# A change to a kernel

A Trainium2 kernel in raw Bass. Each change is traced through the code before it is run; then its result is given, and at the end why.

## The inputs

From the reference program:

~~~python
D_MODEL = 1024
BATCH = 1
SEQ = 512
DEPTH = 1
PLE_DIM = 256
HEAD_DIM = 64
D_CONF = 3 * D_MODEL // 8
D_SHORT = 3 * D_MODEL // 8
D_POOL = D_MODEL - D_CONF - D_SHORT
D_IN = 2 * D_CONF + 3 * D_SHORT + D_POOL
IN_SPLITS = tuple(int(v) for v in np.cumsum([D_CONF, D_CONF, D_SHORT, D_SHORT, D_SHORT]))
CONF_KERNEL = 31
SHORT_KERNEL = 3
POOL_WINDOWS = (2, 4, 8, 16)
N_POOL_GROUPS = len(POOL_WINDOWS)
POOL_GROUP = D_POOL // N_POOL_GROUPS
N_EXPERTS = 32
TOP_K = 4
D_EXPERT = D_MODEL
SWIGLU_LIMIT = 7.0
SWIGLU_ALPHA = 1.702
MOE_BLOCK = 128
LN_EPS = 1e-5
DEEPNORM_ALPHA = float((2 * DEPTH) ** 0.25)
DEEPNORM_BETA = float((8 * DEPTH) ** -0.25)
ATTN_WIDTH = D_MODEL // 2
ATTN_HEADS = 8
ATTN_HEAD_DIM = ATTN_WIDTH // ATTN_HEADS
DILATED_PAIRS = ((128, 1), (512, 4), (2048, 16))
ATTN_BLOCK = 128
ROPE_THETA = 10000.0
HGRN_WIDTH = D_MODEL - ATTN_WIDTH
HGRN_EXPAND = 128
HGRN_HEADS = HGRN_WIDTH // HGRN_EXPAND
HGRN_CHUNK = 16
NORM_EPS = 1e-6
def setup_inputs(seed=0):
    out = dict(first_inputs(seed))
    for name, value in second_inputs(seed + 1).items():
        if name != "x":
            out[name + "_2"] = value
    return out
def setup_inputs(seed=0):
    import zlib
    import numpy as np
    out = dict(_drawn_inputs(seed))
    spreads = {}
    factors = {'conv_a_b': 2.698,
     'ln_a_b': 3.908,
     'router_b': 2.71,
     'b_gate_up': 7.932,
     'b_down': 5.238,
     'norm1_w_2': 4.296,
     'hgrn_norm_w_2': 6.846,
     'norm2_w_2': 13.47,
     'final_norm_w_2': 7.444}
    for name, (base, spread) in spreads.items():
        noise = np.random.default_rng([zlib.crc32(name.encode()), seed]).standard_normal(out[name].shape)
        drawn = base * np.exp(spread * noise) if base else spread * noise
        out[name] = __import__('jax').numpy.asarray(drawn.astype(out[name].dtype))
    for name, factor in factors.items():
        out[name] = (out[name] * factor).astype(out[name].dtype)
    return out
~~~

## The kernel

This version passes the check below. Parts that the changes do not touch are left out, as marked.

~~~python
from contextlib import ExitStack
import numpy as np
import concourse.bass as bass
from concourse import mybir
ALU = mybir.AluOpType
ACT = mybir.ActivationFunctionType
AX = mybir.AxisListType
F32 = mybir.dt.float32
F32R = mybir.dt.float32r
I32 = mybir.dt.int32
U32 = mybir.dt.uint32
P = 128
S = 512
# ... lines 14 to 22 left out
E = 32
# ... lines 24 to 30 left out
CAP = 96
BLOCKS = (S * TOPK + E * (CAP - 1)) // CAP
TABLE = BLOCKS + 4
LEAST_BLOCKS = -(-S * TOPK // CAP)
MAX_PER_EXPERT = -(-S // CAP)
META = 64
NB_META = 57
META_T = META - 1
META_LAST = META - 2
CHUNKS = 2
ROUNDS = 3
GU_PIECES = 8
PIECES = 12
ORDER = [0, 1, 10, 11, 2, 3, 4, 5, 6, 7, 8, 9]
PLACE = [ORDER.index(i) for i in range(PIECES)]
# ... lines 46 to 66 left out
CH = 4096
# ... lines 68 to 83 left out
for _name, _n in (("conv_a_w", NC_T * CONV_A), ("conv_a_b", NC_T), ("ln_a_g", NC_T), ("ln_a_b", NC_T),
                  ("conv_b_w", NC_T * CONV_B), ("pool_scale", 2), ("ln1_g", KT), ("ln1_b", KT),
                  ("norm1", KT), ("norm2", KT), ("hg_norm", HG_HEADS), ("lb", 2 * HG_HEADS),
                  ("eps", 2), ("expert", 1)):
# ... lines 88 to 99 left out
    def wait(self, but=0):
        self.eng.wait_ge(self.sem, self.base + self.n - but)
def build(nc, a):
    ctx = ExitStack()
    with ctx:
# ... lines 105 to 109 left out
        with ExitStack() as alias:
            ring_r = [alias.enter_context(nc.sbuf_tensor(f"ring_r{n}", [P, w], F32R)) for n, w in enumerate(parts)]
# ... lines 112 to 124 left out
        meta = sb("meta", [1, META], I32)
# ... lines 126 to 131 left out
        def ring_at(at, n, of=None):
# ... lines 133 to 141 left out
        before = cst[:, 2 * P:3 * P]
        xT = v(0, KT * S).rearrange("p (k t) -> p k t", k=KT)
        x_hi = ring_at(5 * CH, KT * S, ring_r).rearrange("p (k t) -> p k t", k=KT)
        x_lo = ring_at(4 * CH, KT * S, ring_r).rearrange("p (k t) -> p k t", k=KT)
# ... lines 146 to 158 left out
        AV, AG, CG, BV, BG, PL = [0, 2, 4], [1, 3, 5], [6, 8, 10], [7, 9, 11], [14, 15, 16], [12, 13]
# ... lines 160 to 187 left out
        bias_row = v(4096, 4 * 512)[CAP:CAP + 1, :]
# ... lines 189 to 198 left out
        raw_w = [ring_at(n * HW, HW) for n in range(PIECES)]
        w_lo = [ring_at(n * HW, HW, ring_r) for n in range(PIECES)]
# ... lines 201 to 252 left out
        on = c2[:, 2 * S:6 * S].rearrange("p (j c) -> p j c", j=TT)
# ... lines 254 to 277 left out
        names = """xT_in consts_in xtok_in start_in ln_rows_in late_in table_zeroed h_out scattered y_out z_ready z_evac
# ... lines 279 to 282 left out
            idx_kept tok_kept rows_in bias_in bias_spread seeded hi_done lo_done used gate_done
            sig_done act_ready xt_ready x_hi x_lo turned act_hi act_lo y_copied row_sel_ready sums_ready c2_in s2_ready x2_ready ss_ready
            un_ready unT_ready uT_done_a uT_done_v p_ready p_evac hsig_ready rot_done fK_ready lv_ready lv_upd
            lv_copied asum_ready p_evac_v vt_ready vt_evac o_ready o_evac ostd_ready on_ready oT_ready
            hmix_ready sc_ready sc_done e2_ready pn_ready pt_ready pt_evac pv_ready pv_evac o2_ready h3_ready
            u2T_hi u2T_lo f_ready fs_ready f_evac fhi_done flo_done kt_hi kt_lo fd_ready
            out_ready out_written pool_waited dve_steps pool_steps moe_dve lb_ready
             q_ready""".split()
        s = {n: sem(n) for n in names}
        chunk_in = [sem(f"chunk_in{n}") for n in range(RING)]
        raw_in = [sem(f"raw_in{n}") for n in range(PIECES)]
        sum_in = [sem(f"sum_in{n}") for n in range(TT)]
        swap_in = [sem(f"swap_in{n}") for n in range(2)]
        pre_used = {3: ("z_ready", 4), 4: ("z_ready", 8), 5: ("z_ready", 8), 6: ("z_ready", 12), 7: ("z_ready", 17),
                    8: ("z_ready", 17), 9: ("mix_ready", 2 * TT)}
        post_used = [("p_ready", 2 * (h + 1)) for h in range(10)] + [("vt_ready", 4)]
        assert len(post_used) == HALVES - RING2
        def chunk_cols(n):
            return {4: KT * P, 9: 2 * D}.get(n, CH)
        def chunk(eng, n):
            q = PRE_SLOT[n]
            eng.wait_ge(chunk_in[q], 16 * PRE_SLOT[0:n + 1].count(q))
            return slot(q)
        def after(b, s):
            return b * PIECES + (s + 1)
        def landed(eng, b, s):
            i = ORDER[s]
            eng.wait_ge(raw_in[i], b * 16 if i >= 10 else b * 16 + 16)
        def pair(first, s):
            return {1: 2, 4: 3, 5: 1}.get(s, s % PAIRS) if first else s % PAIRS
        def counted(edge, s):
            return 3 if edge and s in (1, 2) else 1
        def at_cols(h, q, t, n):
            if t == q * P:
                at = (h * TT + q) * P
            else:
                at = HG_HEADS * S + h * (AT_HEAD - S) + AT_ROW[q] - q * P + t - (q + 1) * P
            return AT[:, at:at + n]
        def half_in(eng, h):
            q = h % RING2
            eng.wait_ge(chunk_in[q], 16 * (PRE_SLOT.count(q) + h // RING2 + 1))
        def out_rows(eng, n):
            q = 2 - n
            eng.wait_ge(chunk_in[q], 16 * (PRE_SLOT.count(q) + len(range(q, HALVES, RING2)) + 1))
            return slot(q).rearrange("p (k c) -> p k c", k=KT)
        def bdn_bank(g):
            return bank[3] if g == 6 else bank[5 * (g % 2)]
        def xt_bank(b, q):
            return bank[6 + q] if isinstance(b, int) and b == 0 else bank[4 + q]
        def ffn_used(f):
            return 2 * f + 2 if f < FFN_T else 2 * FFN_T + (f - FFN_T) + 1
        block = ctx.enter_context(nc.Block())
        @block.sync
        def _(sp):
            x_rows = a["xT"].rearrange("p (k t) -> p k t", k=KT)
            sp.dma_start(xT[:, 0:2, :], x_rows[:, 0:2, :]).then_inc(s["start_in"], 16)
            sp.dma_start(slot(0)[:, 0:CH // 4], a["wd"][0, :, 0:CH // 4]).then_inc(s["start_in"], 16)
            sp.dma_start(xT[:, 2:KT, :], x_rows[:, 2:KT, :]).then_inc(s["xT_in"], 16)
            sp.dma_start(slot(0)[:, CH // 4:CH // 2], a["wd"][0, :, CH // 4:CH // 2]).then_inc(s["xT_in"], 16)
            sp.dma_start(slot(0)[:, CH // 2:CH], a["wd"][0, :, CH // 2:CH]).then_inc(chunk_in[0], 16)
            for n in range(1, PRE):
                if n == 2:
                    sp.wait_ge(s["consts_in"], 16 * 9)
                if n in pre_used:
                    sp.wait_ge(s[pre_used[n][0]], pre_used[n][1])
                sp.dma_start(slot(PRE_SLOT[n])[:, 0:chunk_cols(n)], a["wd"][n, :, 0:chunk_cols(n)])\
                  .then_inc(chunk_in[PRE_SLOT[n]], 16)
            sp.wait_ge(s["meta_ready"], 3)
            T = sp.value_load(meta[0:1, META_T:META_T + 1], min_val=LEAST_BLOCKS, max_val=BLOCKS)
# ... lines 352 to 360 stand in the diff
                    elif i == 6:
                        sp.wait_ge(s["plep_ready"], 2 * TT)
                    elif i == 7:
                        sp.wait_ge(s["bdn_ready"], 2 * TT)
                    elif i == 8:
# ... lines 366 to 371 stand in the diff
            sp.dma_start(rowvec[:, D:2 * D], a["rows"][3:4, :].broadcast_to([P, D])).then_inc(s["ln_rows_in"], 16)
            def more_loads(b):
                with sp.If(b[0] < T):
                    block_loads(b[0], False)
                    if b[1:]:
                        more_loads(b[1:])
            with sp.Fori(1, BLOCKS, ROUNDS) as b:
                more_loads([b + q for q in range(ROUNDS)])
            for n in range(HALVES):
                if n < RING2:
                    sp.wait_ge(s["used"], last * PIECES + (PLACE[2 * n + 1] + 1))
                else:
                    sp.wait_ge(s[post_used[n - RING2][0]], post_used[n - RING2][1])
                sp.dma_start(p_raw[n % RING2], a["wp"][n]).then_inc(chunk_in[n % RING2], 16)
                if n == 1:
                    sp.wait_ge(s["y_out"], last * 16)
                    for i in range(TT):
                        sp.dma_start(acc[:, i, :], sum_dram[i * P:(i + 1) * P, :]).then_inc(sum_in[i], 16)
                if n == 2:
                    sp.wait_ge(s["used"], last * PIECES + (PLACE[7] + 1))
                    sp.dma_start(token_row[0:CAP, :], a["tokens"].broadcast_to([CAP, S])).then_inc(s["late_in"], 16)
                    sp.dma_start(c2[:, S:4 * S], a["c2"]).then_inc(s["c2_in"], 16)
                    sp.dma_start(lmask, a["lmask"].rearrange("p (l s) -> p l s", l=8)).then_inc(s["c2_in"], 16)
            for n in range(2):
                sp.wait_ge(s["vt_ready"], 4 + 4 * n)
                sp.dma_start(slot(2 - n), a["wo"][n]).then_inc(chunk_in[2 - n], 16)
            for f in range(FFN_HALVES):
                if f == 0:
                    sp.wait_ge(s["vt_ready"], 8)
                elif f == 2:
                    sp.wait_ge(s["sc_done"], HEADS * TT)
                    sp.wait_ge(s["oT_ready"], TT)
                elif f >= FRAW:
                    sp.wait_ge(s["flo_done"], HALVES + WO_PARTS + f - FRAW + 1)
                sp.dma_start(fraw_w[f % FRAW], a["wf"][f]).then_inc(chunk_in[3 + f % FRAW], 16)
                if f == 2 * FRAW:
                    sp.wait_ge(s["o2_ready"], 2 * TT)
                    sp.dma_start(rowvec[:, 0:D], a["rows"][4:5, :].broadcast_to([P, D])).then_inc(s["ln_rows_in"], 16)
            for i in range(TT - 1):
                sp.wait_ge(s["out_ready"], i + 1)
                sp.dma_start(a["out"][i * P:(i + 1) * P, :], outt[:, i, :]).then_inc(s["out_written"], 16)
            for n in range(2):
                part = slice(n * 512, (n + 1) * 512)
                sp.wait_ge(s["out_ready"], TT + n)
                sp.dma_start(a["out"][(TT - 1) * P:TT * P, part], outt[:, TT - 1, part]).then_inc(s["out_written"], 16)
            sp.wait_ge(s["out_written"], 16 * (TT + 1))
        @block.gpsimd
        def _(pool):
            step = Steps(pool, s["pool_steps"])
            places_row = places[0:CAP, :, :].rearrange("p n o -> p (n o)")
            step.mark(pool.memset(upad[:, :, 0:CONV_A - 1], 0.0))
            step.mark(pool.memset(cpad[:, :, 0:CONV_B - 1], 0.0))
            step.mark(pool.memset(ppad[:, :, 0:POOL_PAD], 0.0))
            pool.memset(pwin[:, :, 0:POOL_PAD], 0.0).then_inc(s["pads_ready"], 1)
            pool.dma_start(slot_dram.rearrange("(p n) o -> p (n o)", p=CAP).bitcast(I32), a["table0"]).then_inc(s["table_zeroed"], 16)
            pool.wait_ge(s["ln_rows_in"], 32)
            for i in range(TT):
                pool.wait_ge(s["hn_ready"], TT)
                pool.tensor_tensor(acc[:, i, :], hn[:, i, :], rowvec[:, 0:D], ALU.mult).then_inc(s["h_ready"], 1)
                pool.wait_ge(s["h_ready"], 2 * i + 1)
                pool.tensor_tensor(acc[:, i, :], acc[:, i, :], rowvec[:, D:2 * D], ALU.add).then_inc(s["h_ready"], 1)
                pool.wait_ge(s["h_ready"], 2 * i + 2)
                pool.dma_start(h_dram[i * P:(i + 1) * P, :], acc[:, i, :]).then_inc(s["h_out"], 16)
            pool.wait_ge(s["table_zeroed"], 16)
            pool.wait_ge(s["dest_ready"], 1)
            for i in range(TT):
                for k in range(TOPK):
                    c = i * TOPK + k
                    pool.indirect_dma_start(slot_dram, bass.IndirectOffsetOnAxis(ap=dest[:, c:c + 1], axis=0),
                                            pairs[:, 4 * c:4 * c + 4], None).then_inc(s["scattered"], 16)
            pool.wait_ge(s["scattered"], 16 * TT * TOPK)
            pool.dma_start(places_row, slot_dram.rearrange("(p n) o -> p (n o)", p=CAP)).then_inc(s["idx_in"], 16)
            pool.wait_ge(s["idx_in"], 16)
            pool.wait_ge(s["h_out"], 16 * TT)
            pool.wait_ge(s["meta_ready"], 3)
            T = pool.value_load(meta[0:1, META_T:META_T + 1], min_val=LEAST_BLOCKS, max_val=BLOCKS)
            def wait_counted(name, value):
                pool.wait_ge(s[name], value)
                pool.sem_inc(s["pool_waited"], 1)
            def gather(b):
                pool.tensor_copy(idx_tok[0:CAP, :], places[0:CAP, bass.ds(b, 1), 1]).then_inc(s["tok_kept"], 1)
                wait_counted("tok_kept", b + 1)
# ... lines 454 to 460 stand in the diff
                pool.partition_broadcast(bias_wide, bias_row).then_inc(s["bias_spread"], 1)
            def keep_rows(b):
                pool.tensor_copy(idx_row[0:CAP, :], places[0:CAP, bass.ds(b, 1), 0]).then_inc(s["idx_kept"], 1)
                pool.tensor_copy(gate_cur[0:CAP, :], places[0:CAP, bass.ds(b, 1), 2].bitcast(F32)).then_inc(s["idx_kept"], 1)
            def rows_out(b):
                wait_counted("y_copied", b * 2 + 2)
                wait_counted("idx_kept", b * 2 + 2)
                pool.indirect_dma_start(sum_dram, bass.IndirectOffsetOnAxis(ap=idx_row[0:CAP, :], axis=0),
                                        y_sb[0:CAP, :], None, bounds_check=S + CAP - 1, compute_op=ALU.add)\
# ... lines 470 to 479 stand in the diff
                keep_rows(b)
            gather(0)
            for i in range(TT):
                if i == TT - 1:
                    pool.wait_ge(s["pleg_ready"], 2 * TT)
                    step(pool.memset(spare_cols.bitcast(F32), 0.0))
                if i == 0:
                    wait_counted("rows_in", 16)
                    spread_bias(0, True)
                pool.wait_ge(s["bdn_done"], 2 * i + 2)
                pool.dma_start(sum_dram[i * P:(i + 1) * P, :], acc[:, i, :]).then_inc(s["sum_begun"], 16)
            block_pool(0, True)
            pool.wait_ge(s["sum_begun"], 16 * TT)
            def more_pool(b):
                with pool.If(b[0] < T):
                    block_pool(b[0], False)
                    if b[1:]:
                        more_pool(b[1:])
            with pool.Fori(1, BLOCKS, ROUNDS) as b:
                more_pool([b + q for q in range(ROUNDS)])
            def head_queries(h):
                lo = (h % 2) * DH
                other = DH - lo
                if h < 2:
                    pool.wait_ge(s["rot_done"], 1 if h == 0 else 8)
                    step(pool.memset(q_only[h][other:other + DH, :], 0.0))
                else:
                    pool.wait_ge(s["sc_ready"], TT * (h - 1))
                pool.tensor_copy(q_only[h % 2][lo:lo + DH, :], qkT[lo:lo + DH, h // 2, :]).then_inc(s["q_ready"], 1)
            for h in range(HEADS):
                head_queries(h)
        @block.scalar
        def _(act):
            act.wait_ge(s["start_in"], 32)
            act.dma_start(par[:, :], a["par"]).then_inc(s["consts_in"], 16)
            act.dma_start(cst[:, :], a["cst"]).then_inc(s["consts_in"], 16)
            act.dma_start(invcnt, a["invcnt"].rearrange("p (i t) -> p i t", i=2)).then_inc(s["consts_in"], 16)
            act.dma_start(poolw[:, :, :], a["poolw"].rearrange("p (i t) -> p i t", i=2)).then_inc(s["consts_in"], 16)
            act.dma_start(rw[:, :, :], a["rw"].rearrange("p (k e) -> p k e", k=KT)).then_inc(s["consts_in"], 16)
            act.dma_start(rb[:, :], a["rb"].broadcast_to([P, E])).then_inc(s["consts_in"], 16)
            act.dma_start(eiota[:, :], a["eiota"].broadcast_to([P, E])).then_inc(s["consts_in"], 16)
            act.dma_start(pairs[:, :].bitcast(I32), a["pairs"]).then_inc(s["consts_in"], 16)
            act.dma_start(blockid[:, :], a["blockid"].broadcast_to([P, META])).then_inc(s["consts_in"], 16)
            def z_hi(c):
                chunk(act, c)
                act.activation(zw_hi[c], zw_raw[c], ACT.Copy).then_inc(s["zhi_done"], 1)
            act.wait_ge(s["xT_in"], 32)
            act.activation(x_hi[:, 0:KT // 2, :], xT[:, 0:KT // 2, :], ACT.Copy).then_inc(s["zhi_done"], 1)
            act.activation(x_hi[:, KT // 2:KT, :], xT[:, KT // 2:KT, :], ACT.Copy).then_inc(s["zhi_done"], 1)
            z_hi(1)
            for j in range(17):
                dst = ppad[:, j - PL[0], POOL_PAD:PP] if j in PL else z[:, j, :]
                if j == PL[0]:
                    act.wait_ge(s["pads_ready"], 1)
                act.wait_ge(s["z_ready"], j + 1)
                act.activation(dst, bank[j % 4][:, :], ACT.Sigmoid if j in AG else ACT.Copy).then_inc(s["z_evac"], 1)
                if j in (1, 5, 9):
                    z_hi(2 + (j - 1) // 4)
            act.dma_start(hn, a["xtok"].rearrange("p (i d) -> p i d", i=TT)).then_inc(s["xtok_in"], 16)
            for r in range(2):
                act.dma_start(rowvec[:, r * D:(r + 1) * D], a["rows"][r:r + 1, :].broadcast_to([P, D]))\
                   .then_inc(s["ln_rows_in"], 16)
            for rows in WO_ROWS:
                for n in range(2):
                    chunk(act, 5 + n)
                    act.activation(wo_hi[n][:, rows], wo_raw[n][:, rows], ACT.Copy).then_inc(s["zhi_done"], 1)
# ... lines 546 to 574 left out
                   .then_inc(s["hT_done_a"], 1)
            act.wait_ge(s["router_ready"], 1)
            act.activation(lgT[0:E, :], bank[0][0:E, :], ACT.Copy).then_inc(s["lgT_ready"], 1)
            act.wait_ge(s["e_ready"], 1)
            act.activation(gate[:, :, :], gate[:, :, :], ACT.Exp).then_inc(s["e_ready"], 1)
            def split_hi(b, s_, first=False, end=None):
                landed(act, b, s_)
                if end is not None:
                    act.wait_ge(s["used"], after(end, PIECES + s_ - 4))
                elif not first or s_ >= 8:
                    act.wait_ge(s["used"], after(b, s_ - 4))
                elif s_ == 1:
                    act.wait_ge(s["plep_ready"], 2 * TT)
                    act.wait_ge(s["ple_evac"], 6)
                elif s_ == 4:
                    act.wait_ge(s["bdn_ready"], 2 * TT)
                elif s_ == 5:
                    act.wait_ge(s["ple_evac"], 2 * TT)
                elif s_ == 6:
                    act.wait_ge(s["used"], after(0, 1))
                elif s_ == 7:
                    act.wait_ge(s["used"], after(0, 4))
                act.activation(w_hi[pair(first, s_)], raw_w[ORDER[s_]], ACT.Copy)\
                   .then_inc(s["hi_done"], counted(first or end is not None, s_))
            def ple_gate(g):
                act.wait_ge(s["pleg_ready"], g + 1)
                if g >= 4:
                    act.wait_ge(s["ple_evac"], g - 3)
                act.activation(sgate[g % 4], bank[1 + g % 2][:, :], ACT.Sigmoid)
                act.wait_ge(s["plep_ready"], g + 1)
                act.activation(pproj[g % 4], bank[3 + g % 2][:, :], ACT.Copy).then_inc(s["ple_parts"], 1)
            act.wait_ge(s["h_ready"], 2 * TT)
            act.wait_ge(s["hnT_ready"], KT)
            def gathered_hi(b):
                act.wait_ge(s["xt_ready"], b + 1)
                for q in range(2):
                    ins = act.activation(xT_hi[:, 4 * q:4 * q + 4, 0:CAP],
                                         xt_bank(b, q)[:, 0:4 * CAP].rearrange("p (k s) -> p k s", k=4), ACT.Copy)
                ins.then_inc(s["x_hi"], 1)
            for g in range(2 * TT):
                if g == 2 * TT - 1:
                    act.wait_ge(s["pleg_ready"], 2 * TT)
                    gathered_hi(0)
                ple_gate(g)
                if g == 2 * TT - 2:
                    split_hi(0, 0, True)
                if g == 2:
                    act.wait_ge(s["gT_ready"], 1)
                    act.activation(GT, bank[6][:, :], ACT.Copy).then_inc(s["GT_ready"], 1)
                if g == 0:
                    act.wait_ge(s["late_in"], 32)
                    act.activation(bdn_parts, bdn, ACT.Copy).then_inc(s["bdn_parts"], 1)
            act.wait_ge(s["meta_ready"], 3)
            T = act.value_load(meta[0:1, META_T:META_T + 1], min_val=LEAST_BLOCKS, max_val=BLOCKS)
            last = act.value_load(meta[0:1, META_LAST:META_LAST + 1], min_val=LEAST_BLOCKS - 1, max_val=BLOCKS - 1)
            def sigmoids(b, c):
                act.wait_ge(s["gate_done"], b * CHUNKS + (c + 1))
                act.activation(sig_sb[0:CAP, :], bank[2 * c][0:CAP, :], ACT.Sigmoid, scale=SW_ALPHA)\
                   .then_inc(s["sig_done"], 1)
            def turned_hi(b, c):
                act.wait_ge(s["turned"], b * CHUNKS + (c + 1))
                act.activation(actT_hi[:, 4 * c:4 * c + 4, 0:CAP],
                               bank[4 + c][:, 0:4 * CAP].rearrange("p (k s) -> p k s", k=4), ACT.Copy)\
                   .then_inc(s["act_hi"], 1)
            def seeds(b, c, first=False):
                if c == 0:
                    act.wait_ge(s["bias_spread"], b + 1)
# ... lines 642 to 648 stand in the diff
                    act.wait_ge(s["act_ready"], b * CHUNKS)
                for h in range(2):
                    q = 2 * c + h
                    ins = act.activation(bank[q][:, :], bias_wide[:, q * 512:(q + 1) * 512], ACT.Identity if h else ACT.Copy,
                                         **(dict(bias=ones[:, 0:1]) if h else {}))
                ins.then_inc(s["seeded"], 1)
            def outputs(b):
                act.wait_ge(s["used"], after(b + 1, 3))
                act.wait_ge(s["idx_kept"], b * 2 + 2)
                for n in range(2):
                    act.activation(y_sb[0:CAP, n * 512:(n + 1) * 512], bank[6 + n][0:CAP, :], ACT.Copy,
                                   scale=gate_cur[0:CAP, :]).then_inc(s["y_copied"], 1)
            def first_chunk(b, first=False):
                sigmoids(b, 0)
                split_hi(b, 9, first)
                split_hi(b, 10, first)
                turned_hi(b, 0)
                split_hi(b, 11, first)
            seeds(0, 0, True)
            for s_ in (1, 4, 5):
                split_hi(0, s_, True)
            seeds(0, 1, True)
            for s_ in range(6, 9):
                split_hi(0, s_, True)
            first_chunk(0, True)
            def half_hi(h):
                half_in(act, h)
                act.activation(p_hi[h % RING2], p_raw[h % RING2], ACT.Copy).then_inc(s["fhi_done"], 1)
            def block_act(b):
# ... lines 678 to 685 stand in the diff
                seeds(b, 1)
                for s_ in range(4, 8):
                    split_hi(b, s_)
                outputs(b - 1)
                split_hi(b, 8)
                first_chunk(b)
            def rest_act(b):
                sigmoids(last, 1)
                split_hi(b, 2, end=last)
                turned_hi(last, 1)
                split_hi(b, 3, end=last)
                half_hi(0)
                half_hi(1)
                outputs(last)
            def more_act(b):
                with act.If(b[0] < T):
                    block_act(b[0])
                    if b[1:]:
                        more_act(b[1:])
            with act.Fori(1, BLOCKS + 1, ROUNDS) as b:
                with act.If(b <= T):
                    more_act([b + q for q in range(ROUNDS)])
                    with act.If(T < b + ROUNDS):
                        rest_act(T)
            def deviation(i):
                act.wait_ge(s["v1_ready"], TT + i + 1)
                act.activation(rstd[:, i:i + 1], mva[:, i, 1:2], ACT.Sqrt, bias=eps_ln).then_inc(s["s2_ready"], 1)
            def mean_square(i):
                act.wait_ge(s["x2_ready"], X2_SECOND[i])
                act.activation(un[:, i, :], h2[:, i, :], ACT.Square, accum_out=rstd[:, 4 + i:5 + i]).then_inc(s["ss_ready"], 1)
                act.wait_ge(s["ss_ready"], 2 * i + 1)
                act.activation(rstd[:, 4 + i:5 + i], rstd[:, 4 + i:5 + i], ACT.Sqrt, bias=eps_rms, scale=1.0 / D)\
                   .then_inc(s["ss_ready"], 1)
            def normed(i):
                act.wait_ge(s["x2_ready"], X2_ROOT[i])
                act.activation(un[:, i, :], h2[:, i, :], ACT.Copy, scale=rstd[:, 4 + i:5 + i]).then_inc(s["un_ready"], 1)
            deviation(0)
            mean_square(0)
            deviation(1)
            normed(0)
            mean_square(1)
            deviation(2)
            normed(1)
            deviation(3)
            mean_square(2)
            mean_square(3)
            for k in range(KT):
                act.wait_ge(s["unT_ready"], k + 1)
                act.activation(uT_hi[:, k, :], bank[k][:, :], ACT.Copy, scale=pcol("norm1", k)).then_inc(s["uT_done_a"], 1)
            half_hi(2)
            act.wait_ge(s["lb_ready"], 1)
            act.activation(small[:, 0:2 * HG_HEADS], small[:, 0:2 * HG_HEADS], ACT.Exp).then_inc(s["lb_ready"], 1)
            for j in range(20):
                act.wait_ge(s["p_ready"], j + 1)
                if j < 4:
                    act.activation(hQ[:, j * S:(j + 1) * S], bank[j % 2][:, :], ACT.Sigmoid).then_inc(s["hsig_ready"], 1)
                elif j < 8:
                    act.activation(hF[:, (j - 4) * S:(j - 3) * S], bank[j % 2][:, :], ACT.Sigmoid).then_inc(s["hsig_ready"], 1)
                elif j < 12:
                    act.activation(hG[:, j - 8, :], bank[j % 2][:, :], ACT.Sigmoid).then_inc(s["hsig_ready"], 1)
                else:
                    m = j - 12
                    if m >= 2:
                        act.wait_ge(s["rot_done"], m - 1)
                    act.activation(raw[:, m % 2, :], bank[j % 2][:, :], ACT.Copy).then_inc(s["p_evac"], 1)
                    act.wait_ge(s["p_evac"], m + 1)
# ... lines 752 to 883 left out
        def _(pe):
# ... lines 885 to 889 left out
            def product(out, x_hi, x_lo, w_hi, w_lo, start, stop):
                pe.matmul(out, x_hi, w_hi, start=start, stop=False, skip_group_check=True)
                pe.matmul(out, x_hi, w_lo, start=False, stop=False, skip_group_check=True)
                return pe.matmul(out, x_lo, w_hi, start=False, stop=stop, skip_group_check=True)
# ... lines 894 to 908 left out
            def z_tile(j):
# ... lines 910 to 914 left out
                for k in range(KT):
                    ins = product(bank[j % 4][:, :], hi[:, k, at:at + P], lo[:, k, at:at + P], x_hi[:, k, :], x_lo[:, k, :],
# ... lines 917 to 1014 left out
            def gathered(b):
                pe.wait_ge(s["rows_in"], b * 16 + 16)
# ... lines 1017 to 1045 left out
            T = pe.value_load(meta[0:1, META_T:META_T + 1], min_val=LEAST_BLOCKS, max_val=BLOCKS)
            last = pe.value_load(meta[0:1, META_LAST:META_LAST + 1], min_val=LEAST_BLOCKS - 1, max_val=BLOCKS - 1)
            pe.wait_ge(s["ple_parts"], 2 * TT - 1)
            def turn(b, c):
                pe.wait_ge(s["act_ready"], b * CHUNKS + (c + 1))
# ... lines 1051 to 1079 left out
            def rest_of_down(b, last=False):
                pe.wait_ge(s["act_lo"], b * CHUNKS)
                down(b, 2, last)
                down(b, 3)
            def block_pe(b, first):
                pe.wait_ge(s["x_lo"], b + 1)
                if first:
                    pe.wait_ge(s["pool_steps"], 4)
                pe.wait_ge(s["seeded"], b * CHUNKS + 1)
# ... lines 1089 to 1099 left out
                pe.wait_ge(s["seeded"], b * CHUNKS + 2)
# ... lines 1101 to 1105 left out
                pe.wait_ge(s["act_lo"], b * CHUNKS + 1)
# ... lines 1107 to 1131 left out
            def more_pe(b):
                with pe.If(b[0] < T):
# ... lines 1134 to 1136 left out
            with pe.Fori(1, BLOCKS + 1, ROUNDS) as b:
                with pe.If(b <= T):
                    more_pe([b + q for q in range(ROUNDS)])
                    with pe.If(T < b + ROUNDS):
                        sum_begun(0)
                        turn(last, 1)
                        rest_of_down(T, True)
                        token_sums(T)
# ... lines 1145 to 1357 left out
        def _(dve):
# ... lines 1359 to 1362 left out
            for q in range(2):
                half = slice(q * KT // 2, (q + 1) * KT // 2)
                dve.wait_ge(s["zhi_done"], q + 1)
                dve.tensor_tensor(x_lo[:, half, :], xT[:, half, :], x_hi[:, half, :].bitcast(F32), ALU.subtract)\
# ... lines 1367 to 1523 left out
            dve.tensor_copy(meta[0:1, 0:NB_META], metaf[0:1, 0:NB_META]).then_inc(s["meta_ready"], 1)
            step(dve.tensor_scalar(metaf[0:1, META_LAST:META_LAST + 1], end[0:1, E - 1:E], -1.0, None, ALU.add))
            dve.tensor_copy(meta[0:1, META_LAST:META_LAST + 1], metaf[0:1, META_LAST:META_LAST + 1])\
               .then_inc(s["meta_ready"], 1)
            dve.tensor_copy(meta[0:1, META_T:META], end[0:1, E - 1:E]).then_inc(s["meta_ready"], 1)
# ... lines 1529 to 1541 left out
            def gathered_lo(b):
# ... lines 1543 to 1547 left out
                ins.then_inc(s["x_lo"], 1)
# ... lines 1549 to 1571 left out
            T = dve.value_load(meta[0:1, META_T:META_T + 1], min_val=LEAST_BLOCKS, max_val=BLOCKS)
            last = dve.value_load(meta[0:1, META_LAST:META_LAST + 1], min_val=LEAST_BLOCKS - 1, max_val=BLOCKS - 1)
            def turned_lo(b, c):
                dve.wait_ge(s["act_hi"], b * CHUNKS + (c + 1))
# ... lines 1576 to 1579 left out
            def activations(b, c):
                own = Steps(dve, s["moe_dve"], b * (2 * CHUNKS) + 2 * c)
# ... lines 1582 to 1584 left out
                dve.wait_ge(s["sig_done"], b * CHUNKS + (c + 1))
                own(dve.tensor_tensor(sig, bank[2 * c][0:CAP, :], sig, ALU.mult))
                dve.scalar_tensor_tensor(act_sb[c][0:CAP, :], sig, TOP_GATE, up, ALU.min, ALU.mult)\
                   .then_inc(s["act_ready"], 1)
# ... lines 1589 to 1613 left out
            def more_dve(b):
                with dve.If(b[0] < T):
# ... lines 1616 to 1618 left out
            with dve.Fori(1, BLOCKS + 1, ROUNDS) as b:
                with dve.If(b <= T):
                    more_dve([b + q for q in range(ROUNDS)])
                    with dve.If(T < b + ROUNDS):
                        rest_dve(T)
# ... lines 1624 to 1626 left out
                    step.mark(dve.bn_stats(stats[:, q, :], bank[2 * i + q][:, :]))
                step.wait()
                dve.bn_aggr(mva[:, i, :], stats[:, :, :].rearrange("p a b -> p (a b)")).then_inc(s["v1_ready"], 1)
                if i == 0:
                    dve.wait_ge(s["ln_rows_in"], 64)
                dve.wait_ge(s["v1_ready"], TT + i + 1)
                for q in range(2):
                    part = slice(q * 512, (q + 1) * 512)
                    ins = dve.scalar_tensor_tensor(acc[:, i, part], bank[2 * i + q][:, :], mva[:, i, 0:1], rowvec[:, part],
                                                   ALU.subtract, ALU.mult)
                ins.then_inc(s["x2_ready"], 1)
            def second_norm(i):
                dve.wait_ge(s["s2_ready"], i + 1)
                step(dve.reciprocal(rstd[:, i:i + 1], rstd[:, i:i + 1]))
                dve.wait_ge(s["x2_ready"], X2_FIRST[i])
                dve.scalar_tensor_tensor(h2[:, i, :], acc[:, i, :], rstd[:, i:i + 1], rowvec[:, D:2 * D], ALU.mult, ALU.add)\
                   .then_inc(s["x2_ready"], 1)
            def first_root(i):
                dve.wait_ge(s["ss_ready"], 2 * i + 2)
                return dve.reciprocal(rstd[:, 4 + i:5 + i], rstd[:, 4 + i:5 + i])
            def first_rms(i):
                step(first_root(i))
                dve.wait_ge(s["un_ready"], i)
                dve.tensor_scalar(un[:, i, :], h2[:, i, :], rstd[:, 4 + i:5 + i], None, ALU.mult).then_inc(s["un_ready"], 1)
            def half_lo(h):
                dve.wait_ge(s["fhi_done"], h + 1)
                dve.tensor_tensor(p_lo[h % RING2], p_raw[h % RING2], p_hi[h % RING2].bitcast(F32), ALU.subtract)\
                   .then_inc(s["flo_done"], 1)
            half_lo(0)
            dve.wait_ge(s["late_in"], 48)
            dve.wait_ge(s["idx_kept"], T * 2)
            step(dve.tensor_copy(token_of[0:CAP, :], idx_row[0:CAP, :]))
            dve.tensor_scalar(token_sel[0:CAP, :], token_row[0:CAP, :], token_of[0:CAP, :], None, ALU.is_equal)\
               .then_inc(s["row_sel_ready"], 1)
            half_lo(1)
            combine(0)
            second_norm(0)
            combine(1)
            first_root(0).then_inc(s["x2_ready"], 1)
            second_norm(1)
            combine(2)
            first_root(1).then_inc(s["x2_ready"], 1)
            combine(3)
            second_norm(2)
            second_norm(3)
            first_rms(2)
            first_rms(3)
            for k in range(KT):
                dve.wait_ge(s["uT_done_a"], k + 1)
                dve.scalar_tensor_tensor(uT_lo[k], bank[k][:, :], pcol("norm1", k), uT_hi[:, k, :].bitcast(F32),
                                         ALU.mult, ALU.subtract).then_inc(s["uT_done_v"], 1)
            half_lo(2)
            H4 = HG_HEADS
            l0, l1 = par[:, PAR["lb"]:PAR["lb"] + H4], par[:, PAR["lb"] + H4:PAR["lb"] + 2 * H4]
            e0, e1, top, lb, lb1 = (small[:, n * H4:(n + 1) * H4] for n in range(5))
            step(dve.tensor_tensor(top, l0, l1, ALU.max))
            step(dve.tensor_tensor(e0, l0, top, ALU.subtract))
            dve.tensor_tensor(e1, l1, top, ALU.subtract).then_inc(s["lb_ready"], 1)
            dve.wait_ge(s["lb_ready"], 2)
            step(dve.tensor_tensor(top, e0, e1, ALU.add))
            step(dve.reciprocal(top, top))
            step(dve.tensor_tensor(lb, e0, top, ALU.mult))
            step(dve.tensor_tensor(lb1, e1, top, ALU.mult))
            for j in range(4):
                part = hQ[:, j * S:(j + 1) * S]
                dve.wait_ge(s["hsig_ready"], j + 1)
                dve.tensor_tensor(part, part, bank[j % 2][:, :], ALU.mult).then_inc(s["p_evac_v"], 1)
# ... lines 1694 to 1699 stand in the diff
                step(dve.tensor_scalar(part, part, lb1[:, j:j + 1], lb[:, j:j + 1], ALU.mult, ALU.add))
                ins = dve.tensor_scalar(hK[:, j * S:(j + 1) * S], part, -1.0, 1.0, ALU.mult, ALU.add)
                if j == 3:
                    ins.then_inc(s["fK_ready"], 1)
                if j % 2 == 0:
                    half_lo(4 + j // 2)
            def rotate(m):
                dve.wait_ge(s["p_evac"], m + 1)
                if m == 0:
                    dve.wait_ge(s["c2_in"], 32)
                step.mark(dve.tensor_tensor(qkT[:, m, :], raw[:, m % 2, :], cosT, ALU.mult))
                dve.wait_ge(swap_in[m % 2], 64 * (m // 2 + 1))
                step(dve.tensor_tensor(swp[:, m % 2, :], swp[:, m % 2, :], sinT, ALU.mult))
                dve.tensor_tensor(qkT[:, m, :], qkT[:, m, :], swp[:, m % 2, :], ALU.add).then_inc(s["rot_done"], 1)
            for n in range(LEVELS + 1):
                dve.wait_ge(s["lv_ready"], n + 1)
                if n == 0:
                    dve.wait_ge(s["fK_ready"], 1)
                    dve.tensor_tensor(hQ, hQ, hF, ALU.mult).then_inc(s["lv_upd"], 1)
                    dve.wait_ge(s["c2_in"], 32)
                elif n < LEVELS:
                    L = 1 << (n - 1)
                    qv = hQ.rearrange("p (n a l) -> p n a l", a=2, l=L)
                    kv = hK.rearrange("p (n a l) -> p n a l", a=2, l=L)
                    tv = tot[n - 1].rearrange("p (n a) -> p n a", a=2)
                    N = HG_HEADS * S // (2 * L)
                    dve.wait_ge(s["lv_upd"], n)
                    step.mark(dve.tensor_tensor(tot[n], tv[:, :, 0], tv[:, :, 1], ALU.mult))
                    step.mark(dve.tensor_tensor(qv[:, :, 1, :], qv[:, :, 1, :],
                                                tv[:, :, 0:1].broadcast_to([P, N, L]), ALU.mult))
                    dve.tensor_tensor(kv[:, :, 0, :], kv[:, :, 0, :], tv[:, :, 1:2].broadcast_to([P, N, L]), ALU.mult)\
                       .then_inc(s["lv_upd"], 1)
                    step.wait()
                for h in range(HG_HEADS):
                    src = bank[2 + h]
                    if n <= TILE_LEVELS:
                        ins = dve.copy_predicated(AT[:, h * S:(h + 1) * S].rearrange("p (j t) -> p j t", j=TT),
                                                  lmask[:, n, :].unsqueeze(1).broadcast_to([P, TT, P]),
                                                  src[:, :].rearrange("p (j t) -> p j t", j=TT))
                    elif n == TILE_LEVELS + 1:
                        for j in range(2):
                            ins = dve.tensor_copy(at_cols(h, 2 * j, (2 * j + 1) * P, P),
                                                  src[:, j * P:(j + 1) * P])
                    else:
                        for j in range(2):
                            ins = dve.tensor_copy(at_cols(h, j, 2 * P, 2 * P), src[:, 2 * j * P:2 * (j + 1) * P])
                ins.then_inc(s["lv_copied"], 1)
                if n < 4:
                    dve.wait_ge(s["hsig_ready"], 9 + n)
                    dve.scalar_tensor_tensor(hG[:, n, :], bank[n % 2][:, :], pcol("hg_norm", n), hG[:, n, :],
                                             ALU.mult, ALU.mult).then_inc(s["p_evac_v"], 1)
                if n >= 5:
                    rotate(n - 5)
                if n % 2:
                    half_lo(6 + n // 2)
            half_lo(11)
            for m in range(5, 8):
                rotate(m)
            def masked(u):
                i = u % TT
                w = (i + 1) * P
                dve.wait_ge(s["sc_ready"], u + 1)
                dve.tensor_tensor_reduce(sc[i], bank[u % 2][:, 0:w], madd[:, S - w:S], -SCALE, -NEG * 4,
                                         ALU.add, ALU.min, att_s[:, i:i + 1]).then_inc(s["sc_done"], 1)
            def weighted(u):
                i = u % TT
# ... lines 1766 to 1874 left out
def constants():
# ... lines 1876 to 1881 left out
    c["invcnt"] = (1.0 / np.minimum(t[None, None, :] + 1, windows.T[:, :, None])).astype(f).reshape(P, 2 * S)
# ... lines 1883 to 1889 left out
    c["expert"] = np.where(p < 2 * E, p % E, -1).astype(f)[:, None]
# ... lines 1891 to 1906 left out
def kernel(**inputs):
# ... lines 1908 to 1931 left out
    gu = x["w_gate_up"][0].reshape(E, 4, 2, P, 2, CHUNKS, 512)
# ... lines 1933 to 1945 left out
    arrays["par"] = np.concatenate(
        [per_channel(x["conv_a_w"][0]), per_channel(x["conv_a_b"]), per_channel(x["ln_a_g"]), per_channel(x["ln_a_b"]),
# ... lines 1948 to 1950 left out
         np.tile(np.array([[LN_EPS, NORM_EPS]], np.float32), (P, 1)), c.pop("expert")], axis=1)
# ... lines 1952 to 1962 left out
    bgu = np.zeros((P, 4 * 512), np.float32)
    bgu[0:E] = bgu[E:2 * E] = x["b_gate_up"][0].reshape(E, 2, CHUNKS, 512).transpose(0, 2, 1, 3).reshape(E, -1)
    arrays["bgu"] = bgu
# ... lines 1966 to 1976 left out
~~~

## The check

Each version is built for the chip and then run in the instruction-level simulator with its race detector on. The run must end, and the outputs must be finite and agree with the reference within bounds. A version can fail by a data race, a semaphore race, a deadlock, NaN or inf, wrong values, a read of memory that it has not written, or a refusal by the build. The simulator fills memory that was never written with NaN and refuses most reads of bytes that still belong to an earlier tile.

## Change 1, to the kernel above

~~~diff
--- before.py
+++ after.py
@@ -352,9 +352,8 @@
             last = sp.value_load(meta[0:1, META_LAST:META_LAST + 1], min_val=LEAST_BLOCKS - 1, max_val=BLOCKS - 1)
             def block_loads(b, first):
                 expert = sp.value_load(meta[0:1, bass.ts(b, 1)], min_val=0, max_val=E - 1)
-                if not first:
-                    sp.wait_ge(s["bias_spread"], b)
-                sp.dma_start(bias_row, a["bgu"][bass.ts(expert, 1), :]).then_inc(s["bias_in"], 16)
+                if first:
+                    sp.dma_start(bias_row, a["bgu"][bass.ts(expert, 1), :]).then_inc(s["bias_in"], 16)
                 for i in range(PIECES):
                     if not first:
                         sp.wait_ge(s["used"], after(b, PLACE[i]) if i >= 10 else after(b - 1, PLACE[i]))
@@ -366,6 +365,10 @@
                         sp.wait_ge(s["pleg_ready"], 2 * TT)
                     sp.dma_start(raw_w[i], a["wmoe"][bass.ts(expert, 1), i].rearrange("o p n -> (o p) n"))\
                       .then_inc(raw_in[i], 16)
+                    if i == (PIECES - 1 if first else 3):
+                        following = sp.value_load(meta[0:1, bass.ds(b + 1, 1)], min_val=0, max_val=E - 1)
+                        sp.wait_ge(s["bias_spread"], b + 1)
+                        sp.dma_start(bias_row, a["bgu"][bass.ts(following, 1), :]).then_inc(s["bias_in"], 16)
             block_loads(0, True)
             sp.wait_ge(s["h_ready"], 2 * TT)
             sp.dma_start(rowvec[:, 0:D], a["rows"][2:3, :].broadcast_to([P, D])).then_inc(s["ln_rows_in"], 16)
@@ -454,7 +457,7 @@
                 pool.indirect_dma_start(xg[0:CAP, :], None, h_dram,
                                         bass.IndirectOffsetOnAxis(ap=idx_tok[0:CAP, :], axis=0))\
                     .then_inc(s["rows_in"], 16)
-            def spread_bias(b, first):
+            def spread_bias(b, first=False):
                 wait_counted("bias_in", b * 16 + 16)
                 if not first:
                     wait_counted("seeded", b * CHUNKS)
@@ -470,10 +473,10 @@
                     .then_inc(s["y_out"], 16)
             def block_pool(b, first):
                 wait_counted("rows_in", b * 16 + 16)
-                if not first:
-                    spread_bias(b, first)
                 wait_counted("xt_ready", b + 1)
                 gather(b + 1)
+                wait_counted("rows_in", b * 16 + 32)
+                spread_bias(b + 1)
                 if not first:
                     rows_out(b - 1)
                     wait_counted("y_out", b * 16)
@@ -642,7 +645,7 @@
                     if first:
                         act.wait_ge(s["bdn_done"], 5)
                     else:
-                        act.wait_ge(s["x_lo"], b + 1)
+                        act.wait_ge(s["act_ready"], b * CHUNKS - 1)
                 elif first:
                     act.wait_ge(s["bdn_done"], 7)
                 else:
@@ -678,8 +681,8 @@
                 split_hi(b, 0)
                 sigmoids(b - 1, 1)
                 gathered_hi(b)
+                seeds(b, 0)
                 split_hi(b, 1)
-                seeds(b, 0)
                 split_hi(b, 2)
                 turned_hi(b - 1, 1)
                 split_hi(b, 3)
@@ -1694,6 +1697,7 @@
                 if j == 2:
                     half_lo(3)
             step.mark(dve.memset(AT, 0.0))
+            dve.wait_ge(s["bias_spread"], T + 1)
             for j in range(4):
                 part = hF[:, j * S:(j + 1) * S]
                 dve.wait_ge(s["hsig_ready"], 5 + j)
~~~

### Trace

1. Hunks in order.
 - sync, top of `block_loads`: the bias load (`bias_row`, `bias_in`) is kept only for the first block, and its wait on `bias_spread >= b` goes with it.
 - sync, inside the piece loop: at i = 11 (first) or i = 3 (others) it loads `meta[b + 1]`, waits `bias_spread >= b + 1`, and loads the following bias row.
 - gpsimd `spread_bias`: `first` gets a default.
 - gpsimd `block_pool(b)`: the spread of block b before `xt_ready` becomes `rows_in >= 16b + 32` and `spread_bias(b + 1)` after `gather(b + 1)`, for block 0 too.
 - scalar `seeds(b, 0)`: `x_lo >= b + 1` becomes `act_ready >= 2b - 1`.
 - scalar `block_act`: `seeds(b, 0)` moves ahead of `split_hi(b, 1)`.
 - vector, late: a wait on `bias_spread >= T + 1` before the hF/hK loop.

2. Do the `bias_in` counts agree? Block 0 adds 16 at the top and 16 after piece 11, giving 32. Block 1 adds 16 at i = 3, giving 48. After block b the total is 16(b + 2). `spread_bias(0, True)` needs 16. `spread_bias(b + 1)` needs 16(b + 1) + 16 = 16(b + 2), exactly that total. In the last block, b = T - 1, it needs 16(T + 1), which `block_loads(T - 1)` supplies. Two loads are never open together, because each first waits for `bias_spread` from the previous one, and that spread itself waited on full `bias_in`. The semaphore keeps one meaning per value.

3. Is `bias_row` overwritten while being read? The load for b + 1 waits `bias_spread >= b + 1`; spread 0 makes 1, spread b makes b + 1. That increment rides on `partition_broadcast` itself, so the read is complete. Closed.

4. Is `bias_wide` overwritten while seeds read it? `spread_bias(b + 1)` waits `seeded >= (b + 1) * CHUNKS`: 2 for the first prefetch, 2T for the last. Each `seeds` call increments once, on its second activation, so 2(b + 1) means both halves of block b have been read. ScalarE is a strict FIFO. The next seeds wait `bias_spread >= b + 2`, so no later increment can fill in for an earlier one.

5. Can block 0 deadlock? sync at i = 11 waits `bias_spread >= 1`. gpsimd reaches `spread_bias(0, True)` at i = 0 of its loop after `rows_in >= 16`, before any `bdn_done` wait, and `bias_in` = 16 was issued at the top of `block_loads(0)`. `block_pool(0)` then needs `xt_ready >= 1`, `rows_in >= 32` from its own gather, `bias_in >= 32`, and `seeded >= 2`. The scalar engine gets there by `seeds(0, 0, True)`, `split_hi` 1, 4, 5, and `seeds(0, 1, True)` on `bdn_done >= 7`; those pieces are issued in `block_loads(0)`. The sum DMAs were issued before `block_pool(0)`. No cycle.

6. Block 1 and a middle block. sync stops at i = 3 on `bias_spread >= b + 1`, holding back pieces 4 to 11 of block b. That value comes from `block_pool(b - 1)`, which needs `seeded >= 2b`, thus `seeds(b - 1, 1)`, thus `act_ready >= 2(b - 1)`. That is work of block b - 2, plus `split_hi(b - 1, 0..3)`. Stages 2 and 3 use pieces 10 and 11, for which `landed` asks only 16(b - 1), loaded in `block_loads(b - 2)`; stages 0 and 1 use pieces 0 and 1 of block b - 1. All were issued earlier.
 On gpsimd, `rows_out(b - 1)` now follows a wait for `seeded >= 2(b + 1)`. In `block_act(b)`, `seeds(b, 1)` stands before `outputs(b - 1)` and waits only `act_ready >= 2b`. `outputs(b - 1)` needs `idx_kept >= 2b`, from `keep_rows(b - 1)` at the end of the previous pool block. `seeds(b, 0)` needs `bias_spread >= b + 1`, from `block_pool(b - 1)`. The chain only goes backwards.

7. Is seeding banks 0 and 1 before `x_lo` safe? `seeds(b, 0)` writes `bank[0]` and `bank[1]`. `activations(b - 1, 0)` reads bank 0 and its `up` operand, and its last op makes `act_ready` 2b - 1. For b = 1 that is 1, for b = T - 1 it is 2T - 3. ScalarE's own read of bank 0 in `sigmoids` raises `sig_done`, which `activations(b - 1, 0)` waits for before that last op, so 2b - 1 covers it too. PE's writes to bank 0 for that chunk preceded `gate_done`, and those to bank 1 preceded the `used` count that `activations` waits for. The other printed users are elsewhere: `xt_bank` gives banks 4 and 5 for b > 0, `turned_hi` 4 and 5, `outputs` 6 and 7. The next PE write to banks 0 and 1 waits `seeded >= 2b + 1`. The Trainium skill makes any same-bank pair a collision; here the value 2b - 1 separates them.

8. Are the new index and its bytes legal? b + 1 reaches at most BLOCKS = 5088 // 96 = 53; `meta[0:57]` is written by the `tensor_copy` over NB_META, so column T is written. The value there is another matter: a plain count of finished experts at block T would be 32, above `max_val=E - 1`. The lines computing `metaf` are left out, so whether it is clamped does not show. The DRAM side is tolerant: `bgu` has 128 rows, rows 32 to 63 repeating 0 to 31, so row 32 is in bounds and finite. The spread result for block T is never seeded.

9. Does the extra spread race with the later phase? `spread_bias(T)` writes `bias_wide` after `seeded >= 2T`, and no seed waits for it any more. The vector engine waits `bias_spread >= T + 1` before its hF/hK loop, covering its first hK write and everything behind it. ScalarE's sigmoids into hF come on `p_ready` alone, ahead of that wait; if hF itself lay over `bias_wide`, they would not be covered by it. The layout lines for `bias_wide`, hF and hK are left out. Printed indirect order exists: gpsimd issues `rows_out(T - 2)` after the spread, and sync waits `y_out >= 16 * last`, i.e. that DMA, before loading `acc` under `sum_in`. `bias_row` is covered the same way, since its reader is the spread.

10. `rows_in` and `pool_waited`. The added wait for 16b + 32 follows the gather issued just before it, and the next block waits the same value. More `pool_waited` increments occur, but no printed line waits on that semaphore.

11. Forecast: counts, bank reuse and liveness all close. The riskiest new access is the surplus spread into `bias_wide` for block T, answered by `dve.wait_ge(s["bias_spread"], T + 1)`. What remains is the unseen layout, and whether meta column T stays within 31. A pass is the likelier result.

Verdict before the run: it passes the check (chance of passing: 66 in 100).

### Result

The version failed with a data race.

~~~text
RaceCondition: Serialization hazard (Pool instruction with Q7 core 0 reading SBUF partitions 96-111 then Pool instruction with Q7 core 6 reading SBUF partitions 96-111): the earlier instruction is Pool instruction #56 and engine Pool is only synchronized with Pool instructions through #54 when the current instruction issues; two Q7 cores both reading, or both writing, the same 16 SBUF partitions at the same time can corrupt data and hang the Pool engine (seen on trn2 hardware). Make the Pool engine wait for the earlier instruction's completion before it issues the current one.
Earlier instruction:
I-916 :  PL PartitionBroadcast out=[dt.float32@room_set+12288:[[24576, 128], [1, 2048]]] in=[dt.float32@room_set+2363392:[[24576, 1], [1, 2048]]] isa_opcode=240 verify=True op_name=PartitionBroadcast _channels=128  update:S[bias_spread]++1
Current instruction:
I-929 :  PL DMACopy out=[dt.float32@sum_rows_set:[[1024, 608], [1, 1024]]] in=[dt.float32@room_set+8192:[[24576, 96], [1, 1024]], dt.uint32@idx_row_set:[[1, 96], [1, 1]], R[Pool_val_607_927]] queue=qPoolDynamic mode=Copy oob_is_err=True cce_op=AluOpType.add single_packet=False ant_dge_precooked=False  update:S[y_out]+=16
~~~

## Trying a fix

The message pairs Pool #56, the `partition_broadcast` that reads row 96 of `bias_row` and increments `bias_spread`, with the `y_out` indirect DMA of `rows_out`; Pool is synchronized only through #54. The change moved `spread_bias(b + 1)` behind `gather(b + 1)` and directly ahead of `rows_out(b - 1)`. Formerly the spread preceded `gather`, whose `tok_kept` wait came after it. Now `y_copied >= 2b` and `idx_kept >= 2b` concern older work, and nothing waits for the broadcast. A repair must make Pool wait for its completion: spread 0 gives 1, so spread b + 1 gives `bias_spread` b + 2. Waiting in `block_pool` immediately after the spread keeps the prefetch and covers `rows_out` and `keep_rows` alike. In block 0 the same wait separates the spread from `keep_rows(0)`.

~~~diff
--- before.py
+++ after.py
@@ -478,4 +478,5 @@
                 wait_counted("rows_in", b * 16 + 32)
                 spread_bias(b + 1)
+                wait_counted("bias_spread", b + 2)
                 if not first:
                     rows_out(b - 1)
~~~

The broadcast must finish before the scatter issues, and the wait needs nothing beyond the broadcast itself, so it adds no cycle. `keep_rows(T - 1)` also stands behind the last spread, so the `idx_kept >= 2T` waits of `outputs(last)` and the vector engine order later reuse of `bias_wide`. Extra `pool_waited` increments look harmless. The main remaining risk is `meta[T]`: its left-out computation might give 32, above `max_val=E - 1`. Chance of passing: 76 in 100.

The patched version passed the check.

The run passed; the patched version was not run on a chip. Waiting for `bias_spread` at b + 2 cures the fault and keeps the prefetch. It gives up the overlap of the broadcast with the rest of `block_pool`, in block 0 too, where `keep_rows(0)` follows and no message asked for it. `spread_bias(0, True)` gets no such wait, and the run raised nothing there. The 32 for `meta[T]` was a guess at left-out lines.

## Why change 1 failed

The rule comes from the message: Pool has to wait for an earlier instruction's completion where two Q7 cores could both read, or both write, the same 16 partitions at the same time. The Trainium skill's GPSIMD page agrees that consecutive Pool instructions are no barrier between cores. Before the change, `tok_kept` was raised by a later Pool instruction, which all eight cores must finish, so its wait covered the broadcast. The hazard is real on trn2: by the message it can corrupt data and hang the Pool engine.

The trace in hindsight. No step examined the new neighbours `spread_bias(b + 1)` and `rows_out(b - 1)` on gpsimd for two Q7 cores meeting on the same partitions. Step 6 noted the new order only for deadlock, and step 3 closed the broadcast's read only against sync's reload.

Step 9 was false in its indirect order: "gpsimd issues `rows_out(T - 2)` after the spread" was taken to mean that `y_out` proves the spread complete. No wait ordered them; issue order was treated as completion order. Its claim that `bias_row` is covered the same way falls with it, as far as it rests on that chain. Step 11 was wrong to name the surplus spread for block T as the riskiest new access. Step 7 overstated the bank rule: two engines collide only in the same bank and the same 32-partition quadrant at the same time, not merely in the same bank. Its ordering by `act_ready` does not depend on that. In the patched version the added wait makes the chain true.

The printed lines showed the missing order: the moved call, and no wait on the broadcast between it and `rows_out`. That the DMA also reads partitions 96-111 is known only from the message.

Step 8's open doubt about a value above `max_val` stands on lines that the patched version also has, and its run did not fail on them.

To carry over. When a Pool compute instruction is moved, find, for each later Pool instruction, which wait on a Pool completion orders the two. Count the moved instruction's Q7 cores from its operand's start partition to see whether two different cores can both read, or both write, the same 16 partitions without such a wait.
